# A change to a kernel

A Trainium2 kernel in raw Bass. Each change is traced through the code before it is run; then its result is given, and at the end why.

## The inputs

From the reference program:

~~~python
D_MODEL = 1024
BATCH = 1
SEQ = 512
DEPTH = 2
N_HEADS = 16
N_KV_GROUPS = 2
HEADS_PER_GROUP = N_HEADS // N_KV_GROUPS
HEAD_DIM = 64
N_KV_PARTS = 6
N_BRANCH = 3
L_CMP = 32
STRIDE_CMP = 16
L_SLC = 64
N_SEL = 16
WINDOW = 512
Q_CHUNK = 64
CONV_WIDTH = 31
FFN_HIDDEN = -(-(8 * D_MODEL) // (3 * 256)) * 256
EPS = 1e-6
NEG = -1e30
FORCE = 1e9
CHUNK = 64
N_MEM = 256
A_GROUPS = 4
A_GROUP_DIM = 128
A_WIDTH = A_GROUPS * A_GROUP_DIM
A_BLOCK = 128
FOX_HEADS = 8
FOX_HEAD_DIM = 64
FOX_WIDTH = FOX_HEADS * FOX_HEAD_DIM
Q_BLOCK = 128
POOL_WINDOWS = (2, 4, 8, 16)
POOL_GROUP_DIM = 128
POOL_WIDTH = len(POOL_WINDOWS) * POOL_GROUP_DIM
CONV_WIDTH_2 = 512
CONV_K = 3
MIX_WIDTH = 1024
EVEN_IN = 2 * A_WIDTH + 3 * FOX_WIDTH + FOX_HEADS
ODD_IN = POOL_WIDTH + 3 * CONV_WIDTH_2
XA_HEADS = 4
XA_HEAD_DIM = 128
XA_WIDTH = XA_HEADS * XA_HEAD_DIM
D_FF = -(-(8 * D_MODEL) // (3 * 256)) * 256
N_EVEN = (DEPTH + 1) // 2
N_ODD = DEPTH // 2
_drawn_inputs = setup_inputs
def setup_inputs(seed=0):
    out = dict(first_inputs(seed))
    for name, value in second_inputs(seed + 1).items():
        if name != "x":
            out[name + "_2"] = value
    return out
def setup_inputs(seed=0):
    import zlib
    import numpy as np
    out = dict(_drawn_inputs(seed))
    spreads = {}
    factors = {'a_ln_b': 2.719,
     'cmp_pos_k': 8.0,
     'b_norm': 3.994,
     'g_xa_2': 8.0,
     'g_mem_2': 5.565,
     'xa_gq_2': 8.0,
     'xa_gk_2': 8.0,
     'e_g_qn_2': 6.368,
     'e_g_kn_2': 5.733,
     'o_s_pool_2': 3.029}
    for name, (base, spread) in spreads.items():
        noise = np.random.default_rng([zlib.crc32(name.encode()), seed]).standard_normal(out[name].shape)
        drawn = base * np.exp(spread * noise) if base else spread * noise
        out[name] = __import__('jax').numpy.asarray(drawn.astype(out[name].dtype))
    for name, factor in factors.items():
        out[name] = (out[name] * factor).astype(out[name].dtype)
    return out
~~~

## The kernel

This version passes the check below. Parts that the changes do not touch are left out, as marked.

~~~python
from contextlib import ExitStack
import numpy as np
import concourse.bass as bass
from concourse import mybir
F32 = mybir.dt.float32
FR = mybir.dt.float32r
ALU = mybir.AluOpType
ACT = mybir.ActivationFunctionType
AXX = mybir.AxisListType.X
P = 128
S = 512
NT = S // P
D = 1024
KD = D // P
F = 2816
KF = F // P
HALF = 64
HEADS = 16
FOX = 8
XAH = 4
MEM = 256
TAPS = 31
NCMP = 31
LCMP = 32
STRIDE = 16
EPS = 1e-6
NEG = -1e30
BIG = 3e38
# ... lines 29 to 33 left out
RING_BANKS = 4
# ... lines 35 to 49 left out
    def __init__(self, sem):
        self.sem, self.total = sem, 0
    def reserve(self, n):
        base = self.total
        self.total += n
        return base
def after(eng, signal, value):
    if isinstance(value, int) and value <= 0:
        return
    eng.wait_ge(signal.sem, value)
# ... lines 60 to 70 left out
        self.at = 16512
# ... lines 72 to 84 left out
        self.ssq = self.place("ssq", [P, S])
        self.square_at = self.at
        self.square = self.place("square", [P, 2, S])
        self.pre = self.place("pre", [P, 2, S])
        self.up_at = self.at
        self.up = self.place("up", [P, 2, S])
        self.cols = self.place("cols", [P, NCOLS + KD])
        self.sq = {n: self.place(n, [P, P]) for n in SQUARES}
        self.small = self.place("small", [P, 256])
        self.eps = self.place("eps", [P, 1])
        self.arena0 = self.at
        self.at += ARENA * 1024
        self.psum = ctx.enter_context(nc.psum_tensor("psum", [P, 8, S], F32))
# ... lines 98 to 101 left out
        self.banks_freed = self.flag("banks_freed")
# ... lines 103 to 106 left out
    def place(self, name, shape, dtype=F32, offset=None):
# ... lines 108 to 113 left out
        return self.nc.alloc_sbuf_tensor_at(name, shape, dtype, offset=offset)
    def arena(self, name, kib, shape, dtype=F32):
        return self.place(name, shape, dtype, offset=int(self.arena0 + kib * 1024))
    def flag(self, name):
        if name not in self.flags:
            self.flags[name] = Signal(self.ctx.enter_context(self.nc.semaphore(name)))
        return self.flags[name]
    def col(self, name, i=0):
        return self.cols[:, bass.ds(AT[name] + i, 1)]
# ... lines 123 to 159 left out
    def gpsimd(self, pool):
        pass
    def scalar(self, act):
        pass
    def vector(self, dve):
        pass
    def tensor(self, pe):
        pass
# ... lines 168 to 180 left out
    def gpsimd(self, pool):
        c = self.c
        pool.memset(c.eps[:], EPS).then_inc(self.eps_set.sem, 1)
        for k, n in enumerate(SQUARES):
            pool.dma_start(c.sq[n][:], c.dram["squares"][k]).then_inc(c.consts.sem, 16)
    def scalar(self, act):
        act.sem_inc(self.c.weights_high.sem, SLOTS)
        act.wait_ge(self.cols_in.sem, 16)
        act.wait_ge(self.eps_set.sem, 1)
# ... lines 190 to 194 left out
        fn, mix, both = (slice(AT[n], AT[n] + KD) for n in ("final_norm", "g_mix", "fn_mix"))
        dve.tensor_tensor(cols[:, both], cols[:, fn], cols[:, mix], ALU.mult).then_inc(self.gains_merged.sem, 1)
    def tensor(self, pe):
        pe.sem_inc(self.c.panels_used.sem, SLOTS)
class FirstPanels(Stage):
    def __init__(self, c):
        self.c = c
    def scalar(self, act):
        for n in range(SLOTS, 2 * SLOTS):
            self.c.split_high(act, n, 1, n)
        act.wait_ge(self.c.consts.sem, 16 * len(SQUARES))
    def vector(self, dve):
        for n in range(SLOTS, 2 * SLOTS):
            self.c.split_low(dve, n, 1, n)
        dve.wait_ge(self.c.consts.sem, 16 * len(SQUARES))
    def tensor(self, pe):
        pe.wait_ge(self.c.consts.sem, 16 * len(SQUARES))
class Prepare(Stage):
    def __init__(self, c, gain, norm=None):
        self.c, self.gain, self.norm = c, gain, norm
        self.high, self.ready = c.flag("x_high"), c.flag("x_ready")
        self.high0, self.ready0 = self.high.reserve(KD), self.ready.reserve(KD)
# ... lines 217 to 263 left out
    def __init__(self, c, source, now=False):
        self.c, self.source, self.now, self.step = c, source, now, 0
        c.last_norm = self
        self.stat, self.root, self.done = c.flag("stat"), c.flag("root_s"), c.flag("rstd_s")
# ... lines 268 to 292 left out
    def tensor(self, pe):
        if self.now:
            self.sums(pe)
            self.along(pe)
    def scalar(self, act):
        c = self.c
        act.wait_ge(self.stat.sem, self.stat0 + 1)
        after(act, self.done, self.done0)
        c.nc.scalar.activation(c.root_tok[:], c.psum[:, 5, 0:NT], ACT.Sqrt, bias=c.eps[:]).then_inc(self.root.sem, 1)
# ... lines 302 to 313 left out
        self.stat, self.root, self.done = c.flag("stat"), c.flag("root_s"), c.flag("rstd_s")
        self.spread = c.flag("rstd_spread")
        self.stat0, self.root0, self.first = self.stat.reserve(1), self.root.reserve(2), self.done.reserve(6)
        self.done0 = self.first + 4
        self.spread0 = self.spread.reserve(1)
        self.scaled = c.flag("x_scaled")
# ... lines 320 to 336 left out
        for bank, r in ((self.BANK, self.one), (4, c.rstd_tok)):
# ... lines 338 to 367 left out
    def __init__(self, c, weights, pairs, source, norm, hidden=None, conv=None):
        self.c, self.weights, self.pairs, self.source, self.norm = c, weights, pairs, source, norm
        self.hidden, self.conv, self.taps = hidden, conv, None
        self.panel0, self.product0 = c.take_panels(2 * pairs), c.take_products(2 * pairs)
        self.gated = c.flag("gated")
        self.made = c.flag("made")
        self.high = c.flag("hidden_high")
        self.ready = c.flag("hidden_ready")
# ... lines 376 to 463 left out
    def __init__(self, c, weights, act_parts, source, cuts, pack, gain, bias=None, last=False, weighted=False):
        self.c, self.weights, self.parts, self.source = c, weights, act_parts, source
        self.weighted = weighted
        self.cuts, self.pack, self.gain, self.bias, self.last = cuts, pack, gain, bias, last
        self.norm = c.last_norm
        self.per = KD * len(cuts) // pack
        self.panel0, self.product0 = c.take_panels(self.per), c.take_products(KD)
# ... lines 471 to 475 left out
        self.high, self.ready = c.flag("x_high"), c.flag("x_ready")
# ... lines 477 to 497 left out
        repeat(sp, self.turns, turn, straight=self.last)
# ... lines 499 to 523 left out
        repeat(pe, self.turns, turn, straight=self.last)
# ... lines 525 to 552 left out
        repeat(pool, self.turns, turn, straight=self.weighted)
# ... lines 554 to 571 left out
        repeat(act, self.turns, turn, straight=self.last or self.weighted)
# ... lines 573 to 597 left out
        repeat(dve, self.turns, turn, straight=self.last)
class Store(Stage):
    def __init__(self, c, source):
        self.c, self.source = c, source
        self.out_done = c.flag("out_done")
# ... lines 603 to 609 left out
    def __init__(self, eng, signal):
        self.eng, self.flag = eng, signal
    def link(self, ins):
        ins.then_inc(self.flag.sem, 1)
        self.flag.total += 1
        self.eng.wait_ge(self.flag.sem, self.flag.total)
class Convolution(Stage):
    PAIRS, SHARED, WHOLE = ((0, 1), (2, 3), (4, 5)), (4, 5), (6, 7)
# ... lines 618 to 623 left out
        self.parts = (c.arena("conv_high", 34, [P, KD, S], FR), c.arena("conv_low", 50, [P, KD, S], FR))
        self.diag = c.arena("tap_diagonals", 34, [P, 2 * self.SLOTS_OF_TAPS, P], FR)
        self.wide = (c.arena("conv_in_high", 66, [P, 4, PAD + S], FR),
                     c.arena("conv_in_low", 75, [P, 4, PAD + S], FR))
        self.sq = c.arena("conv_square", 66, [P, 4, S])
# ... lines 629 to 642 left out
        self.high, self.ready = c.flag("conv_high_s"), c.flag("conv_ready")
        self.ready0 = 0
# ... lines 645 to 652 left out
        for _ in range(count):
# ... lines 654 to 671 left out
        c, first = self.c, AT["dw_w"] + 4 * TAPS
        act.activation(self.w_high[:], c.cols[:, first:first + 4 * TAPS], ACT.Copy).then_inc(self.w_rounded.sem, 1)
    def split_taps_low(self, dve):
        c, first = self.c, AT["dw_w"] + 4 * TAPS
# ... lines 676 to 688 left out
        for _ in range(count):
# ... lines 690 to 787 left out
    def __init__(self, c, buffer, width, signal):
        self.buffer, self.width, self.done = buffer, width, c.flag(signal)
    def gpsimd(self, pool):
        pool.memset(self.buffer[:, :, 0:self.width], 0.0).then_inc(self.done.sem, 1)
class Project(Stage):
    def __init__(self, c, weights, count, parts, source, norm, dest, scale=None, func=None, pad=0, first=0):
        self.c, self.weights, self.count, self.parts, self.source = c, weights, count, parts, source
        self.norm, self.dest, self.scale, self.func, self.pad, self.first = norm, dest, scale, func, pad, first
        self.panel0, self.product0 = c.take_panels(count), c.take_products(count)
# ... lines 797 to 853 left out
    def __init__(self, c, weights, parts, source, dest, tiles_=NT, norm=None, func=None):
        self.c, self.weights, self.parts, self.source = c, weights, parts, source
        self.dest, self.tiles, self.norm, self.func = dest, tiles_, norm, func
        self.panel0, self.product0 = c.take_panels(4), c.take_products(4)
# ... lines 858 to 907 left out
    def __init__(self, sums):
        self.sums = sums
    def scalar(self, act):
        self.sums.square_all(act)
# ... lines 912 to 914 left out
        self.c, self.tiles, self.heads, self.width, self.held_until = c, tiles, heads, width, wait
# ... lines 916 to 918 left out
        self.squares, self.stat = c.flag("hn_square"), c.flag("hn_stat")
        self.root, self.done = c.flag("hn_root"), c.flag("hn_inverse")
        self.s0, self.t0 = self.squares.reserve(n), self.stat.reserve(n)
        self.r0, self.d0 = self.root.reserve(1), self.done.reserve(1)
# ... lines 923 to 938 left out
    def scalar(self, act):
        c = self.c
        act.wait_ge(self.stat.sem, self.t0 + len(self.tiles))
        act.activation(self.r[:], c.psum[:, 7, 0:len(self.tiles) * self.nt * self.heads], ACT.Sqrt,
                       bias=c.eps[:]).then_inc(self.root.sem, 1)
    def vector(self, dve):
        dve.wait_ge(self.root.sem, self.r0 + 1)
        dve.reciprocal(self.r[:], self.r[:]).then_inc(self.done.sem, 1)
# ... lines 947 to 949 left out
        self.spread, self.done = c.flag("hn_spread"), c.flag("hn_done")
        self.wide = c.flag("hn_wide")
# ... lines 952 to 983 left out
    def __init__(self, c, source, count, parts, first, waits):
        self.c, self.from_, self.count, self.parts, self.first, self.waits = c, source, count, parts, first, waits
        self.turned, self.high = c.flag("o_turned"), c.flag("o_high")
        self.ready = c.flag("o_ready")
        self.t0, self.h0, self.r0 = self.turned.reserve(count), self.high.reserve(count), self.ready.reserve(count)
# ... lines 989 to 1010 left out
class KeysValues(Stage):
# ... lines 1012 to 1014 left out
        self.panel0, self.product0 = c.take_panels(self.PARTS), c.take_products(self.PARTS)
        c.take_products(2)
        self.parts = (c.arena("xb_high", 0, [P, KD, S], FR), c.arena("xb_low", 16, [P, KD, S], FR))
        self.cmp = c.arena("kv_cmp", 56, [P, 2, S])
        self.keys = c.arena("keys", 60, [P, 4, S])
        self.values = c.arena("values", 68, [P, 2, NT, P])
# ... lines 1021 to 1063 left out
    def low(self, dve, m):
# ... lines 1065 to 1069 left out
    def vector(self, dve):
        c = self.c
        dve.wait_ge(self.norm.done.sem, self.norm.done0 + 2)
        for j in range(self.PARTS):
# ... lines 1074 to 1077 left out
            elif j % 2 == 0:
                b = j // 2 - 1
                dve.tensor_tensor(self.keys[0:64, 2 * b, :], bank[0:64], c.rstd[0:64, :], ALU.mult).then_inc(
# ... lines 1081 to 1089 left out
        dve.sem_inc(c.banks_freed.sem, 2)
        self.low(dve, 6)
        self.low(dve, 7)
    def gpsimd(self, pool):
        c = self.c
        for b in range(2):
            pool.wait_ge(self.written.sem, b + 1)
            pool.wait_ge(c.banks_freed.sem, self.product0 + 3 + 2 * b)
            pool.dma_start(self.keys[64:128, 2 * b, :], self.keys[0:64, 2 * b, :]).then_inc(self.key_copies.sem, 16)
            pool.dma_start(self.keys[0:64, 2 * b + 1, :], self.keys[64:128, 2 * b + 1, :]).then_inc(
                self.key_copies.sem, 16)
class CompressBlocks(Stage):
    def __init__(self, comp):
        self.comp = comp
    def gpsimd(self, pool):
        self.comp.load(pool)
    def vector(self, dve):
        self.comp.blocks(dve)
class Compress(Stage):
    def __init__(self, c, kv):
        self.c, self.kv = c, kv
        self.w1 = c.arena("phi_w1", 32, [P, 2, LCMP * HALF])
        self.blk = c.arena("cmp_blocks", 48, [P, 2, LCMP, 32])
# ... lines 1113 to 1120 stand in the diff
    def load(self, pool):
        c = self.c
        pool.wait_ge(c.banks_freed.sem, self.kv.source.product0 + KD)
        for t, n in ((self.w1, "phi_w1"), (self.pos, "cmp_pos"), (self.w2, "phi_w2")):
            pool.dma_start(t[:], c.dram[n]).then_inc(self.loaded.sem, 16)
        pool.wait_ge(self.blocked.sem, 4)
        pool.memset(self.kc[:], 0.0).then_inc(self.cleared.sem, 1)
        pool.memset(self.vc[:], 0.0).then_inc(self.cleared.sem, 1)
    def blocks(self, dve):
        c = self.c
        dve.wait_ge(self.loaded.sem, 48)
        dve.wait_ge(c.banks_freed.sem, self.kv.product0 + 2)
        for j in range(2):
            v = self.kv.cmp[:, j, :].rearrange("p (n l) -> p l n", l=STRIDE)
            for h in range(2):
                dve.tensor_tensor(self.blk[:, j, h * STRIDE:(h + 1) * STRIDE, 0:NCMP], v[:, :, h:h + NCMP],
                                  self.pos[:, j, h * STRIDE:(h + 1) * STRIDE].rearrange(
                                      "p (l a) -> p l a", a=1).to_broadcast([P, STRIDE, NCMP]),
                                  ALU.add).then_inc(self.blocked.sem, 1)
    def vector(self, dve):
        c = self.c
# ... lines 1142 to 1148 stand in the diff
                q = slice(32 * h, 32 * h + NCMP)
                dve.tensor_copy(self.vc[q, g, h * HALF:(h + 1) * HALF],
                                c.psum[q, 7 - 3 * g, h * HALF:(h + 1) * HALF]).then_inc(self.kept.sem, 1)
    def scalar(self, act):
        act.wait_ge(self.hidden.sem, 1)
        act.activation(self.hid[:, :, 0:NCMP], self.c.psum[:, 4, 0:64].rearrange("p (a n) -> p a n", a=2)[:, :, 0:NCMP],
                       ACT.Silu).then_inc(self.silued.sem, 1)
    def tensor(self, pe):
        c = self.c
        halves = [slice(0, 64), slice(64, 128)]
        for j in range(2):
            pe.wait_ge(self.blocked.sem, 2 * j + 2)
            for l in range(LCMP):
                for q in halves:
                    mm = pe.matmul(c.psum[q, 4, j * 32:j * 32 + NCMP], self.w1[q, j, l * HALF:(l + 1) * HALF],
                                   self.blk[q, j, l, 0:NCMP], start=(l == 0), stop=(l == LCMP - 1),
                                   skip_group_check=True)
        mm.then_inc(self.hidden.sem, 1)
        pe.wait_ge(self.silued.sem, 1)
        pe.wait_ge(self.gates.kept.sem, 1)
# ... lines 1169 to 1174 left out
        for g, q in enumerate(halves):
            for h in range(4):
                mm = pe.matmul(c.psum[32 * h:32 * h + NCMP, 7 - 3 * g, h * HALF:(h + 1) * HALF],
                               self.hid[q, 1, 0:NCMP], self.w2[q, 1, :], start=True, stop=True,
                               skip_group_check=True)
        mm.then_inc(self.mapped.sem, 1)
class Gates(Stage):
    N = 3 * HEADS
    def __init__(self, c, source, norm):
# ... lines 1184 to 1191 left out
    def tensor(self, pe):
# ... lines 1193 to 1206 left out
        mm.then_inc(self.turned.sem, 1)
    def scalar(self, act):
        c = self.c
        c.ahead(c.split_high, act, self.panel0, 0, 0, 1)
        act.wait_ge(c.banks_freed.sem, self.product0 + 1)
        act.activation(c.pre[0:self.N, 0, :], c.pre[0:self.N, 0, :], ACT.Sigmoid).then_inc(self.done.sem, 1)
    def vector(self, dve):
# ... lines 1214 to 1216 left out
        dve.tensor_tensor(c.pre[n, 0, :], c.psum[n, self.product0 % RING_BANKS, :], c.rstd[n, :],
                          ALU.mult).then_inc(c.banks_freed.sem, 1)
        dve.wait_ge(c.banks_freed.sem, self.product0 + 1)
        dve.sem_inc(c.banks_freed.sem, 3)
        c.ahead(c.split_low, dve, self.panel0, 0, 0, 1)
        dve.wait_ge(self.turned.sem, 1)
        dve.tensor_copy(self.gates[:], c.psum[:, 5, 0:256].rearrange("p (i n) -> p i n", i=NT)[:, :, 0:self.N]
                        ).then_inc(self.kept.sem, 1)
# ... lines 1225 to 1240 stand in the diff
        pool.wait_ge(self.comp.hidden.sem, 1)
# ... lines 1242 to 1337 stand in the diff
            yield h, slice(64 * h, 64 * h + 64), slice(64 - 64 * h, 128 - 64 * h)
    def scalar(self, act):
        act.wait_ge(self.c.banks_freed.sem, self.project.product0 + KD)
        for h, own, _ in self.rows():
            act.activation(self.twice[h][own], self.q[own], ACT.Copy).then_inc(self.high_done.sem, 1)
    def vector(self, dve):
        for h, own, _ in self.rows():
            dve.wait_ge(self.high_done.sem, h + 1)
            dve.tensor_tensor(self.low[own], self.q[own], self.twice[h][own].bitcast(F32), ALU.subtract).then_inc(
                self.low_done.sem, 1)
    def gpsimd(self, pool):
        for h, own, other in self.rows():
# ... lines 1350 to 1365 stand in the diff
    def vector(self, dve):
        for k in range(4):
            keys = self.kv.keys[:, k, :]
            dve.wait_ge(self.high.sem, k + 1)
            dve.tensor_tensor(self.odd[0:64, k, :], keys[0:64], self.odd[0:64, k, :].bitcast(F32),
# ... lines 1371 to 1376 stand in the diff
    LAG = 4
    def __init__(self, c, name, kind, q, tiles_, where, **more):
        self.c, self.kind, self.q, self.tiles, self.more = c, kind, q, tiles_, more
        self.branches = 2 if kind == "sparse" else 1
        self.units = [(h, b, i) for h in range(2) for b in range(self.branches) for i in range(NT)]
        self.U = len(self.units)
        a = where
        self.scores_sb = [c.arena(f"{name}_sc{k}", a[0] + 2 * k, [P, S]) for k in range(self.RING)]
# ... lines 1385 to 1404 left out
    def v(self, signal, it, u):
        return self.b0[signal] + u + 1 + self.U * it
# ... lines 1407 to 1413 left out
    def small(self, k, u):
        return self.c.small[:, 16 * k + u % self.U:16 * k + u % self.U + 1]
    def tensor(self, pe):
        c, U, ring = self.c, self.U, self.RING
        sparse = self.kind == "sparse"
        self.more["wait_tensor"](pe)
        def body(it, groups, steps, first):
            for s in steps:
# ... lines 1422 to 1433 left out
                if u < U and (u >= 0 or not first):
                    h, b, i = self.units[u % U]
                    pair = it * P - (P if u < 0 else 0)
# ... lines 1437 to 1575 left out
    def __init__(self, c, items, wait, signal):
        self.c, self.items, self.held_until = c, items, wait
        self.done = c.flag(signal)
        self.d0 = self.done.total
        self.done.reserve(16 * len(items))
    def value(self):
        return self.d0 + 16 * len(self.items)
    def gpsimd(self, pool):
        self.held_until(pool)
        for dst, src in self.items:
            pool.dma_start(dst, src).then_inc(self.done.sem, 16)
# ... lines 1587 to 1623 left out
    def gpsimd(self, pool):
        pool.wait_ge(self.us.norm.stat.sem, self.us.norm.stat0 + 1)
        pool.wait_ge(self.loads.done.sem, self.loads.value())
        pool.memset(self.w[64:128, :, 0:64], 0.0).then_inc(self.masked.sem, 1)
    def scalar(self, act):
        c = self.c
        for g in range(4):
            act.wait_ge(self.made.sem, g + 1)
            act.activation(self.parts[0][:, g, :], c.up[:, g % 2, :], ACT.Copy).then_inc(self.high.sem, 1)
# ... lines 1633 to 1717 left out
    def __init__(self, c, lf):
        self.c, self.lf = c, lf
# ... lines 1720 to 1751 left out
    def gpsimd(self, pool):
        pool.memset(self.t[0][:, 0:self.W], 0.0).then_inc(self.pads.sem, 1)
        pool.memset(self.t[1][:, 0:self.W], 0.0).then_inc(self.pads.sem, 1)
# ... lines 1755 to 1774 left out
    def __init__(self, c, hgg, project, pads):
        self.c, self.hgg, self.project, self.pads = c, hgg, project, pads
        self.xg = c.arena("pool_xg", 65, [P, 4, 2 + S])
        self.chain = c.flag("vector_chain")
    def gpsimd(self, pool):
        pool.memset(self.xg[:, :, 0:2], 0.0).then_inc(self.pads.sem, 1)
# ... lines 1781 to 1833 left out
    def __init__(self, mem):
        self.mem = mem
    def gpsimd(self, pool):
        self.mem.load(pool)
# ... lines 1838 to 1889 left out
    def __init__(self, c, weights, mem, dest):
        self.c, self.weights, self.mem, self.dest = c, weights, mem, dest
        self.panel0, self.product0 = c.take_panels(4), c.take_products(4)
# ... lines 1893 to 1910 left out
    def scalar(self, act):
        for j in range(4):
            self.c.ahead(self.c.split_high, act, self.panel0, j, 0, 4)
# ... lines 1914 to 1920 left out
class MemoryAttention(Stage):
    SCALE = 1.0 / float(np.sqrt(P))
# ... lines 1923 to 2011 left out
    def low(self, dve, h):
# ... lines 2013 to 2016 left out
class From:
    def __init__(self, ready, ready0):
        self.ready, self.ready0 = ready, ready0
def plan(c):
    stages = []
    def add(stage):
        stages.append(stage)
        return stage
# ... lines 2025 to 2028 left out
    def memory_attention(layer, free, w_out, mixer_parts, source):
        mem = Memory(c, layer, free, source)
        add(MemoryLoad(mem))
        res = add(Residual(c, w_out, mixer_parts, source, [KD], 1, ("g_xa", KD * layer)))
# ... lines 2033 to 2038 left out
        keys = add(MemoryKeys(c, f"xa_wk{layer}", mem, mk))
# ... lines 2040 to 2043 left out
        rows = [c.pre[:, 0, :], c.pre[:, 1, :], c.up[:, 0, :], c.up[:, 1, :]]
        qsum = HeadSums(c, f"xq_rms{layer}", [q[:, h, :] for h in range(XAH)], 1, S, queries, rows)
        rows = [c.square[:, k // 2, k % 2 * MEM:(k % 2 + 1) * MEM] for k in range(XAH)]
# ... lines 2047 to 2055 left out
        def normed(eng):
            eng.wait_ge(hn.done.sem, hn.d0 + XAH)
            eng.wait_ge(c.banks_freed.sem, keys.product0 + XAH + RING_BANKS)
        att = add(MemoryAttention(c, layer, q, mk, mv, parts, normed))
        res = add(Residual(c, f"xa_wo{layer}", parts, att, [XAH], 2, ("g_ffn", KD * layer)))
# ... lines 2061 to 2071 left out
    res = add(Residual(c, "pw2", conv.parts, conv, [KD], 1, ("ffn_norm", 0), bias="pw2_b"))
    norm = add(Norm(c, res))
    res = feed_forward("ffn_in0", "ffn_out0", res, norm, ("kv_norm", 0))
    norm = add(Norm(c, res))
    kv = add(KeysValues(c, res, norm))
    comp = Compress(c, kv)
    add(CompressBlocks(comp))
    q = c.arena("queries", 72, [P, KD, S])
    qp = add(Project(c, "w_q", KD, kv.parts, kv, norm, q, scale=0.125))
# ... lines 2081 to 2111 stand in the diff
    parts = (c.arena("ey_high", 0, [P, KD, S], FR), c.arena("ey_low", 16, [P, KD, S], FR))
    u, v = c.arena("u", 32, [P, 4, S]), c.arena("v", 40, [P, NT, 512])
    ws, gv, bs = c.arena("w_s", 48, [P, 4, P]), c.arena("g_v", 50, [P, 512]), c.arena("b_s", 52, [P, 4, P])
    qk, vv = c.arena("fox_qk", 54, [P, 8, S]), c.arena("fox_v", 70, [P, NT, 512])
    tri = c.arena("tri", 84, [P, S])
    bf, mask = c.place("b_f", [P, FOX]), c.place("mask", [P, P])
    hidden_read = res.product0 + KD
# ... lines 2119 to 2138 left out
    rows = [c.pre[:, 0, :], c.pre[:, 1, :], c.up[:, 0, :], c.up[:, 1, :], c.square[:, 0, :], c.square[:, 1, :],
# ... lines 2140 to 2155 left out
    att = add(CausalAttention(c, "fox", "fox", qk[:, 0:4, :], 4, (borrowed + 8, borrowed + 16, (78, 80, 82, 84)), keys=qk[:, 4:8, :], values=vv,
# ... lines 2157 to 2159 left out
    split = add(Split(c, o, 4, parts, 4, lambda pe: pe.wait_ge(att.added.sem, fox_done)))
    res, norm = memory_attention(0, lambda pool: pool.wait_ge(att.added.sem, fox_done), "e_w_out", parts,
                                 From(split.ready, split.r0 - 4))
    res = feed_forward("ffn2_in0", "ffn2_out0", res, norm, ("g_mix", KD))
# ... lines 2164 to 2213 left out
def rows(w, per=2):
    k, n = w.shape
    return w.reshape(k // P // per, per, P, n).transpose(0, 2, 1, 3).reshape(k // P // per, P, per * n)
# ... lines 2217 to 2297 left out
def kernel(**inputs):
# ... lines 2299 to 2302 left out
    dram = {n: nc.dram_tensor(n, a.shape, mybir.dt.from_np(a.dtype), kind="ExternalInput").ap()
            for n, a in arrays.items()}
    dram["out"] = nc.dram_tensor("out", [KD, P, S], F32, kind="ExternalOutput").ap()
# ... lines 2306 to 2308 left out
~~~

## The check

Each version is built for the chip and then run in the instruction-level simulator with its race detector on. The run must end, and the outputs must be finite and agree with the reference within bounds. A version can fail by a data race, a semaphore race, a deadlock, NaN or inf, wrong values, a read of memory that it has not written, or a refusal by the build. The simulator fills memory that was never written with NaN and refuses most reads of bytes that still belong to an earlier tile.

## Change 1, to the kernel above

~~~diff
--- before.py
+++ after.py
@@ -1113,8 +1113,8 @@
         self.pos = c.place("cmp_pos", [P, 2, LCMP])
         self.w2 = c.place("phi_w2", [P, 2, HALF])
         self.vc = c.arena("cmp_values", 56, [P, 2, 4 * HALF])
-        self.kc = c.arena("cmp_keys", 58, [P, 2, 32])
-        self.hid = c.arena("cmp_hidden", 58.25, [P, 2, 32])
+        self.kc = c.arena("cmp_keys", 58, [P, 2, 64])
+        self.hid = c.arena("cmp_hidden", 58.5, [P, 2, 32])
         self.loaded, self.cleared = c.flag("phi_loaded"), c.flag("cmp_cleared")
         self.blocked, self.hidden, self.silued = c.flag("blocked"), c.flag("phi_hidden"), c.flag("phi_silu")
         self.mapped, self.kept = c.flag("phi_mapped"), c.flag("cmp_kept")
@@ -1142,7 +1142,9 @@
         dve.wait_ge(self.cleared.sem, 2)
         dve.wait_ge(self.mapped.sem, 1)
         for g in range(2):
-            dve.tensor_copy(self.kc[:, g, 0:NCMP], c.psum[:, 6 - g, 0:NCMP]).then_inc(self.kept.sem, 1)
+            for h in range(2):
+                q = slice(64 * h, 64 * h + 64)
+                dve.tensor_copy(self.kc[q, g, 32 * h:32 * h + NCMP], c.psum[q, 6 - g, 0:NCMP]).then_inc(self.kept.sem, 1)
         dve.wait_ge(self.mapped.sem, 2)
         for g in range(2):
             for h in range(4):
@@ -1225,16 +1227,13 @@
 class CompressedAttention(Stage):
     def __init__(self, c, q, kv, comp, gates, project):
         self.c, self.q, self.kv, self.comp, self.gates, self.project = c, q, kv, comp, gates, project
-        self.bias = c.arena("cmp_bias", 48, [P, NT, HEADS, 32])
-        self.o = c.arena("o", 32, [P, NT, D])
-        self.t = c.arena("cmp_scores", 0, [P, 2, 256])
-        self.prob = c.arena("cmp_probs", 8, [P, 4, 256])
-        self.pt = c.arena("cmp_probs_turned", 4, [P, 2, 256])
-        self.m = c.arena("cmp_small", 6, [P, 8, 32])
-        names = ("cs_loaded", "cs_scores", "cs_scored", "cs_exp", "cs_prob", "cs_turned", "cs_copied", "cs_out",
-                 "cs_kept")
-        (self.loaded, self.scores, self.scored, self.exped, self.probs, self.turned, self.copied, self.out,
-         self.kept) = [c.flag(n) for n in names]
+        self.bias = c.arena("cmp_bias", 38, [P, NT, HEADS, 32])
+        self.t = c.arena("cmp_scores", 48, [P, 2, NT, 8 * 32])
+        self.m = c.arena("cmp_small", 8, [P, 8, 32])
+        self.pt = c.arena("cmp_probs_turned", 30, [P, 4, S])
+        self.loaded, self.scores, self.added = c.flag("cs_loaded"), c.flag("cs_scores"), c.flag("cs_added")
+        self.scored, self.exped, self.probs = c.flag("cs_scored"), c.flag("cs_exp"), c.flag("cs_prob")
+        self.turned, self.copied = c.flag("cs_turned"), c.flag("cs_copied")
         self.chain = c.flag("vector_chain")
     def gpsimd(self, pool):
         c = self.c
@@ -1242,96 +1241,73 @@
         pool.dma_start(self.bias[:], c.dram["cmp_bias"]).then_inc(self.loaded.sem, 16)
     def tensor(self, pe):
         c = self.c
-        pe.wait_ge(self.comp.kept.sem, 10)
+        pe.wait_ge(self.comp.kept.sem, 12)
         pe.wait_ge(self.gates.turned.sem, 1)
         pe.wait_ge(self.gates.kept.sem, 1)
-        pe.wait_ge(c.banks_freed.sem, self.project.product0 + KD)
-        for s in range(8 + 3):
-            if s < 8:
-                g, i = divmod(s, NT)
-                after(pe, self.scored, s - 1)
-                for h in range(8):
-                    half = slice(64 * (h % 2), 64 * (h % 2) + 64)
-                    mm = pe.matmul(c.psum[:, 4 + h % 2 + 2 * (s % 2), h * 32:(h + 1) * 32],
-                                   self.q[half, 4 * g + h // 2, i * P:(i + 1) * P], self.comp.kc[half, g, :],
-                                   start=True, stop=True, skip_group_check=True)
-                mm.then_inc(self.scores.sem, 1)
-            u = s - 2
-            if 0 <= u < 8:
-                pe.wait_ge(self.probs.sem, u + 1)
-                after(pe, self.copied, u - 1)
-                for a in range(2):
-                    mm = pe.transpose(c.psum[:, 2 * (u % 2), a * P:(a + 1) * P], self.prob[:, u % 4, a * P:(a + 1) * P],
-                                      c.sq["ident"][:])
-                mm.then_inc(self.turned.sem, 1)
-            u = s - 3
-            if u >= 0:
-                pe.wait_ge(self.copied.sem, u + 1)
-                after(pe, self.kept, u - 1)
-                for a in range(2):
-                    mm = pe.matmul(c.psum[:, 1 + 2 * (u % 2), a * 256:(a + 1) * 256],
-                                   self.pt[:, u % 2, a * P:(a + 1) * P], self.comp.vc[:, u // NT, :], start=True,
-                                   stop=True, skip_group_check=True)
-                mm.then_inc(self.out.sem, 1)
+        pe.wait_ge(c.banks_freed.sem, self.gates.product0 + RING_BANKS)
+        for g in range(2):
+            for i in range(NT):
+                for h in range(4):
+                    at = 256 * (i % 2) + 64 * h
+                    mm = pe.matmul(c.psum[:, 2 * g + i // 2, at:at + 64], self.q[:, 4 * g + h, i * P:(i + 1) * P],
+                                   self.comp.kc[:, g, :], start=True, stop=True, skip_group_check=True)
+            mm.then_inc(self.scores.sem, 1)
+    def turn(self, pe, g):
+        c = self.c
+        pe.wait_ge(self.probs.sem, g + 1)
+        for a in range(2):
+            for i in range(NT):
+                mm = pe.transpose(c.psum[:, 4 + 2 * g + a, i * P:(i + 1) * P], self.t[:, g, i, a * P:(a + 1) * P],
+                                  c.sq["ident"][:])
+            mm.then_inc(self.turned.sem, 1)
     def scalar(self, act):
         act.preload_act_table(ACT.Exp)
-        for s in range(8 + 2):
-            if s < 8:
-                act.wait_ge(self.scored.sem, s + 1)
-                after(act, self.turned, s - 3)
-                act.activation(self.prob[:, s % 4, :], self.t[:, s % 2, :], ACT.Exp).then_inc(self.exped.sem, 1)
-            u = s - 2
-            if u >= 0:
-                act.wait_ge(self.turned.sem, u + 1)
-                after(act, self.out, u - 1)
-                act.activation(self.pt[:, u % 2, :], self.c.psum[:, 2 * (u % 2), 0:256], ACT.Copy).then_inc(
-                    self.copied.sem, 1)
+        for g in range(2):
+            act.wait_ge(self.scored.sem, g + 1)
+            act.activation(self.t[:, g], self.t[:, g], ACT.Exp).then_inc(self.exped.sem, 1)
+        for k in range(4):
+            act.wait_ge(self.turned.sem, k + 1)
+            act.activation(self.pt[:, k, :], self.c.psum[:, 4 + k, :], ACT.Copy).then_inc(self.copied.sem, 1)
     def vector(self, dve):
         self.ch = Chain(dve, self.chain)
         dve.wait_ge(self.loaded.sem, 16)
         dve.wait_ge(self.gates.kept.sem, 1)
-        for s in range(8 + 4):
-            if s < 8:
-                self.score(dve, s)
-            if 0 <= s - 1 < 8:
-                self.share(dve, s - 1)
-            u = s - 4
-            if u >= 0:
-                dve.wait_ge(self.out.sem, u + 1)
-                g, i = divmod(u, NT)
-                dve.tensor_copy(self.o[:, i, g * 512:(g + 1) * 512], self.c.psum[:, 1 + 2 * (u % 2), :]).then_inc(
-                    self.kept.sem, 1)
-    def heads(self, buffer):
-        return buffer.rearrange("p (h n) -> p h n", h=8)
-    def row(self, k, u):
-        return self.m[:, 4 * (u % 2) + k, 0:8]
-    def wide(self, k, u):
-        return self.row(k, u).rearrange("p (h a) -> p h a", a=1).to_broadcast([P, 8, 32])
-    def score(self, dve, u):
-        c, (g, i), t = self.c, divmod(u, NT), self.heads(self.t[:, u % 2, :])
-        dve.wait_ge(self.scores.sem, u + 1)
-        after(dve, self.exped, u - 1)
-        for a in range(2):
-            s = c.psum[:, 4 + a + 2 * (u % 2), 0:256].rearrange("p (h n) -> p h n", h=8)[:, a:8:2, :]
-            self.ch.link(dve.tensor_tensor(t[:, a:8:2, :], s, self.bias[:, i, 8 * g + a:8 * g + 8:2, :], ALU.add))
-        self.ch.link(dve.tensor_reduce(self.row(0, u), t, AXX, ALU.max))
-        dve.tensor_tensor(t, t, self.wide(0, u), ALU.subtract).then_inc(self.scored.sem, 1)
-    def share(self, dve, u):
-        c, (g, i), p = self.c, divmod(u, NT), self.heads(self.prob[:, u % 4, :])
-        dve.wait_ge(self.exped.sem, u + 1)
-        self.ch.link(dve.tensor_reduce(self.row(1, u), p, AXX, ALU.add))
-        self.ch.link(dve.reciprocal(self.row(2, u), self.row(1, u)))
-        self.ch.link(dve.tensor_tensor(self.row(3, u), self.row(2, u), self.gates.gates[:, i, 8 * g:8 * g + 8],
+        for g in range(2):
+            self.score(dve, g)
+        for g in range(2):
+            self.share(dve, g)
+    def rows(self, g):
+        return self.t[:, g].rearrange("p i (h n) -> p (i h) n", h=8)
+    def small(self, k, g):
+        return self.m[:, 4 * g + k, :]
+    def wide(self, k, g):
+        return self.small(k, g).rearrange("p (h a) -> p h a", a=1).to_broadcast([P, 32, 32])
+    def score(self, dve, g):
+        c = self.c
+        dve.wait_ge(self.scores.sem, g + 1)
+        self.ch.link(dve.tensor_tensor(self.t[:, g], c.psum[:, 2 * g:2 * g + 2, :].rearrange(
+            "p b (i n) -> p (b i) n", i=2), self.bias[:, :, 8 * g:8 * g + 8, :].rearrange("p i h n -> p i (h n)"),
+            ALU.add))
+        dve.sem_inc(self.added.sem, 1)
+        self.ch.link(dve.tensor_reduce(self.small(0, g), self.rows(g), AXX, ALU.max))
+        dve.tensor_tensor(self.rows(g), self.rows(g), self.wide(0, g), ALU.subtract).then_inc(self.scored.sem, 1)
+    def share(self, dve, g):
+        c = self.c
+        dve.wait_ge(self.exped.sem, g + 1)
+        self.ch.link(dve.tensor_reduce(self.small(1, g), self.rows(g), AXX, ALU.add))
+        self.ch.link(dve.reciprocal(self.small(2, g), self.small(1, g)))
+        self.ch.link(dve.tensor_tensor(self.small(3, g).rearrange("p (i h) -> p i h", i=NT),
+                                       self.small(2, g).rearrange("p (i h) -> p i h", i=NT),
+                                       self.gates.gates[:, :, 8 * g:8 * g + 8], ALU.mult))
+        self.ch.link(dve.tensor_scalar(self.small(3, g)[:, 0:8], self.small(3, g)[:, 0:8], c.col("seen"), None,
                                        ALU.mult))
-        if i == 0:
-            self.ch.link(dve.tensor_scalar(self.row(3, u), self.row(3, u), c.col("seen"), None, ALU.mult))
-        dve.tensor_tensor(p, p, self.wide(3, u), ALU.mult).then_inc(self.probs.sem, 1)
+        dve.tensor_tensor(self.rows(g), self.rows(g), self.wide(3, g), ALU.mult).then_inc(self.probs.sem, 1)
 class StackQueries(Stage):
     def __init__(self, c, q, project):
         self.c, self.q, self.project = c, q, project
         self.twice = (c.place("queries_even", [P, KD, S], FR, offset=c.xh_at),
                       c.place("queries_odd", [P, KD, S], FR, offset=c.xl_at))
-        self.low = c.arena("queries_low", 12, [P, KD, S])
+        self.low = c.arena("queries_low", 12, [P, KD, S], FR)
         self.high_done, self.low_done, self.copied = c.flag("q_high"), c.flag("q_low"), c.flag("q_copied")
     def rows(self):
         for h in range(2):
@@ -1350,16 +1326,17 @@
             pool.wait_ge(self.high_done.sem, h + 1)
             pool.dma_start(self.twice[h][other], self.twice[h][own]).then_inc(self.copied.sem, 16)
 class StackKeys(Stage):
-    def __init__(self, c, kv, after_stage):
-        self.c, self.kv, self.after = c, kv, after_stage
+    def __init__(self, c, kv, gates):
+        self.c, self.kv, self.gates = c, kv, gates
         self.even = c.arena("keys_even", 60, [P, 4, S], FR)
-        self.odd = c.arena("keys_odd", 48, [P, 4, S], FR)
+        self.odd = c.arena("keys_odd", 0, [P, 4, S], FR)
         self.high, self.done = c.flag("k_high"), c.flag("k_stacked")
     def scalar(self, act):
         act.wait_ge(self.kv.key_copies.sem, 64)
-        act.wait_ge(self.after.kept.sem, 8)
+        act.wait_ge(self.gates.turned.sem, 1)
         for k in range(4):
             act.activation(self.odd[:, k, :], self.kv.keys[:, k, :], ACT.Copy).then_inc(self.high.sem, 1)
+    def evens(self, act):
         for k in range(4):
             act.wait_ge(self.done.sem, 2 * k + 1)
             act.activation(self.even[0:64, k, :], self.kv.keys[0:64, k, :], ACT.Copy).then_inc(self.high.sem, 1)
@@ -1371,6 +1348,190 @@
                               ALU.subtract).then_inc(self.done.sem, 1)
             dve.tensor_tensor(self.even[64:128, k, :], keys[64:128], self.odd[64:128, k, :].bitcast(F32),
                               ALU.subtract).then_inc(self.done.sem, 1)
+class EvenKeys(Stage):
+    def __init__(self, keys):
+        self.keys = keys
+    def scalar(self, act):
+        self.keys.evens(act)
+class BranchAttention(Stage):
+    ROUNDS, SETS, TURNED, RING, BIASES = 4 * KD, 4, 2, 8, 3
+    ORDER, LAID = (3, 2, 0, 1), (0, 1, 3, 2)
+    TURN_LAG, OUT_LAG = 2, 3
+    def __init__(self, c, stacked, keys, kv, comp, cmp_att, gates, distance, dist):
+        self.c, self.stacked, self.keys, self.kv, self.comp = c, stacked, keys, kv, comp
+        self.cmp, self.gates, self.distance, self.dist = cmp_att, gates, distance, dist
+        wide = [c.place("probs_a", [P, 1024], offset=c.square_at), c.place("probs_b", [P, 1024], offset=c.up_at),
+                c.arena("probs_c", 48, [P, 1024]), c.arena("probs_d", 52, [P, 1024])]
+        second = [c.arena(f"probs_second{k}", 8 + k, [P, 256]) for k in range(self.SETS)]
+        self.p = [(w[:, 896:1024], s[:], w[:, 512:896], w[:, 0:512]) for w, s in zip(wide, second)]
+        turned = [c.arena(f"probs_turned{k}", 38 + 5 * k, [P, 1280]) for k in range(self.TURNED)]
+        self.pt = [(t[:, 0:512], t[:, 512:896], t[:, 896:1152], t[:, 1152:1280]) for t in turned]
+        self.biases = (c.pre[:, 0, :], c.pre[:, 1, :], c.ssq[:])
+        self.parts = (c.arena("o_high", 72, [P, KD, S], FR), stacked.low)
+        r = self.ROUNDS
+        names = (("at_staged", HEADS), ("at_scores", 3 * r), ("at_scored", 4 * r), ("at_probs", 4 * r),
+                 ("at_coef", 2 * r), ("at_fox", 4 * r), ("at_turned", 3 * r), ("at_copied", 3 * r), ("at_added", r),
+                 ("at_out", r), ("o_high", KD), ("o_ready", KD))
+        (self.biased, self.scores, self.scored, self.probs, self.coef, self.scaled, self.turned, self.copied,
+         self.first, self.out, self.high, self.ready) = [c.flag(n) for n, _ in names]
+        assert all(c.flag(n).reserve(count) == 0 for n, count in names)
+        self.ready0 = 0
+    def head(self, n):
+        return 2 * (n // 4) + n % 2
+    def branch(self, n):
+        return n % 4 // 2
+    def scored_at(self, n, i):
+        return 4 * n + self.ORDER.index(i) + 1
+    def score_bank(self, i):
+        c = self.c
+        return (c.psum[:, 1, 384:512], c.psum[:, 2, 0:256], c.psum[:, 1, 0:384], c.psum[:, 0, :])[i]
+    def turn_bank(self, t):
+        c = self.c
+        return (c.psum[:, 3, :], c.psum[:, 4, 0:384], c.psum[:, 5, 0:256], c.psum[:, 4, 384:512])[t]
+    def stat(self, k, n):
+        at = 32 * k + 4 * (n % self.RING)
+        return self.c.small[:, at:at + 4]
+    def gpsimd(self, pool):
+        c = self.c
+        pool.wait_ge(self.dist.done.sem, self.dist.value())
+        for k in range(self.BIASES):
+            self.slope(pool, k)
+        for n in range(self.ROUNDS):
+            if n >= 2 and self.head(n) != self.head(n - 1) and n % 4 >= 2 and self.head(n) + self.BIASES < HEADS:
+                self.slope(pool, self.head(n) + self.BIASES)
+            for i in self.ORDER:
+                p = self.p[n % self.SETS][i]
+                pool.wait_ge(self.coef.sem, 2 * n + 2)
+                pool.tensor_scalar(p, p, self.stat(3, n)[:, i:i + 1], None, ALU.mult).then_inc(self.scaled.sem, 1)
+    def slope(self, pool, head):
+        if head >= self.BIASES:
+            last = 4 * ((head - self.BIASES) // 2) + 2 + (head - self.BIASES) % 2
+            pool.wait_ge(self.scored.sem, 4 * last + 4)
+        pool.tensor_scalar(self.biases[head % self.BIASES], self.distance[:], self.c.col("slopes", head), None,
+                           ALU.mult).then_inc(self.biased.sem, 1)
+    def tensor(self, pe):
+        pe.wait_ge(self.stacked.copied.sem, 32)
+        pe.wait_ge(self.stacked.low_done.sem, 2)
+        pe.wait_ge(self.keys.high.sem, 8)
+        pe.wait_ge(self.keys.done.sem, 8)
+        pe.wait_ge(self.kv.copied.sem, 2)
+        pe.wait_ge(self.cmp.added.sem, 2)
+        for s in range(self.ROUNDS + self.OUT_LAG):
+            if s < self.ROUNDS:
+                self.score(pe, s)
+            if s < 2:
+                self.cmp.turn(pe, s)
+            if 0 <= s - self.TURN_LAG < self.ROUNDS:
+                self.turn(pe, s - self.TURN_LAG)
+            if 0 <= s - self.OUT_LAG:
+                self.weigh(pe, s - self.OUT_LAG)
+    def score(self, pe, n):
+        c, h, b, pair = self.c, n % 2, self.branch(n), n // 4
+        g, own = pair // 4, slice(64 * h, 64 * h + 64)
+        keys = (self.keys.even, self.keys.odd)[h][:, 2 * b + g, :]
+        for i in self.ORDER:
+            out, t, width = self.score_bank(i), slice(i * P, (i + 1) * P), (i + 1) * P
+            if n >= 1 and i != 0:
+                pe.wait_ge(self.scored.sem, self.scored_at(n - 1, {3: 3, 2: 0, 1: 1}[i]))
+            pe.matmul(out, self.stacked.twice[h][:, pair, t], keys[:, 0:width], start=True, stop=False,
+                      skip_group_check=True)
+            mm = pe.matmul(out, self.stacked.low[own, pair, t], keys[own, 0:width], start=False, stop=True,
+                           skip_group_check=True)
+            if i != 2:
+                mm.then_inc(self.scores.sem, 1)
+    def turn(self, pe, n):
+        c = self.c
+        if n == 0:
+            pe.wait_ge(self.cmp.copied.sem, 4)
+        pe.wait_ge(self.scaled.sem, 4 * n + 4)
+        for t in self.LAID:
+            out = self.turn_bank(t)
+            if t == 0:
+                after(pe, self.first, n)
+            elif t != 3:
+                after(pe, self.copied, 3 * (n - 1) + self.LAID.index(t) + (t == 1))
+            for i in range(t, NT):
+                mm = pe.transpose(out[:, (i - t) * P:(i - t + 1) * P], self.p[n % self.SETS][i][:, t * P:(t + 1) * P],
+                                  c.sq["ident"][:])
+            if t != 1:
+                mm.then_inc(self.turned.sem, 1)
+    def weigh(self, pe, n):
+        c, h, b, pair = self.c, n % 2, self.branch(n), n // 4
+        g, own = pair // 4, slice(64 * h, 64 * h + 64)
+        acc = c.psum[:, 6 + pair % 2, :]
+        if n % 4 == 0:
+            after(pe, self.ready, pair - 1)
+            at = slice(P * (pair % 2), P * (pair % 2) + P)
+            pe.matmul(acc, self.comp.vc[:, g, at], self.cmp.pt[:, pair // 2, :], start=True, stop=False,
+                      skip_group_check=True)
+        for t in self.LAID:
+            if t == 0:
+                pe.wait_ge(self.first.sem, n + 1)
+            else:
+                pe.wait_ge(self.copied.sem, 3 * n + self.LAID.index(t))
+            mm = pe.matmul(acc[own, t * P:S], self.kv.values[:, b, t, 64 * g:64 * g + 64], self.pt[n % self.TURNED][t],
+                           start=False, stop=(n % 4 >= 2 and t == self.LAID[-1]), skip_group_check=True)
+        mm.then_inc(self.out.sem, 1)
+    def scalar(self, act):
+        act.preload_act_table(ACT.Exp)
+        for s in range(self.ROUNDS + self.TURN_LAG):
+            if s < self.ROUNDS:
+                for i in self.ORDER:
+                    p = self.p[s % self.SETS][i]
+                    act.wait_ge(self.scored.sem, self.scored_at(s, i))
+                    act.activation(p, p, ACT.Exp, bias=self.stat(0, s)[:, i:i + 1], scale=-1.0,
+                                   accum_out=self.stat(1, s)[:, i:i + 1]).then_inc(self.probs.sem, 1)
+            n = s - self.TURN_LAG
+            if n >= 0:
+                for t in self.LAID[1:]:
+                    act.wait_ge(self.turned.sem, 3 * n + {1: 2, 3: 2, 2: 3}[t])
+                    after(act, self.out, n - self.TURNED + 1)
+                    act.activation(self.pt[n % self.TURNED][t], self.turn_bank(t), ACT.Copy).then_inc(
+                        self.copied.sem, 1)
+            n = s - self.OUT_LAG
+            if n >= 0 and n % 4 == 3:
+                self.keep_high(act, n // 4)
+        self.keep_high(act, KD - 1)
+    def keep_high(self, act, pair):
+        act.wait_ge(self.out.sem, 4 * pair + 4)
+        act.activation(self.parts[0][:, pair, :], self.c.psum[:, 6 + pair % 2, :], ACT.Copy).then_inc(self.high.sem, 1)
+    def vector(self, dve):
+        c = self.c
+        dve.wait_ge(self.cmp.probs.sem, 2)
+        for s in range(self.ROUNDS + self.OUT_LAG):
+            if s < self.ROUNDS:
+                self.bias_and_max(dve, s)
+            if 0 <= s - 1 < self.ROUNDS:
+                n = s - 1
+                dve.wait_ge(self.probs.sem, 4 * n + 4)
+                dve.reciprocal(self.stat(2, n), self.stat(1, n)).then_inc(self.coef.sem, 1)
+                dve.wait_ge(self.coef.sem, 2 * n + 1)
+                column = (self.branch(n) + 1) * HEADS + self.head(n)
+                dve.tensor_tensor(self.stat(3, n), self.stat(2, n), self.gates.gates[:, :, column], ALU.mult).then_inc(
+                    self.coef.sem, 1)
+            n = s - self.TURN_LAG
+            if 0 <= n < self.ROUNDS:
+                dve.wait_ge(self.turned.sem, 3 * n + 1)
+                after(dve, self.out, n - self.TURNED + 1)
+                dve.tensor_copy(self.pt[n % self.TURNED][0], self.turn_bank(0)).then_inc(self.first.sem, 1)
+            n = s - self.OUT_LAG
+            if n >= 0 and n % 4 == 3:
+                pair = n // 4
+                dve.wait_ge(self.high.sem, pair + 1)
+                dve.tensor_tensor(self.parts[1][:, pair, :], c.psum[:, 6 + pair % 2, :],
+                                  self.parts[0][:, pair, :].bitcast(F32), ALU.subtract).then_inc(self.ready.sem, 1)
+    def bias_and_max(self, dve, n):
+        head = self.head(n)
+        for i in self.ORDER:
+            width = (i + 1) * P
+            if n % 4 < 2:
+                dve.wait_ge(self.biased.sem, head + 1)
+            after(dve, self.turned, 3 * (n - self.SETS) + 3)
+            dve.wait_ge(self.scores.sem, 3 * n + {3: 1, 2: 2, 0: 2, 1: 3}[i])
+            dve.tensor_copy(self.stat(4, n)[:, i:i + 1], self.c.eps[:])
+            dve.tensor_tensor_reduce(self.p[n % self.SETS][i], self.score_bank(i),
+                                     self.biases[head % self.BIASES][:, S - width:S], -1.0, BIG, ALU.add, ALU.min,
+                                     self.stat(0, n)[:, i:i + 1]).then_inc(self.scored.sem, 1)
 class CausalAttention(Stage):
     RING, PROBS = 4, 8
     SCORE_BANKS, TURN_BANKS = (4, 5, 6, 3), (7, 0)
@@ -2081,31 +2242,17 @@
     gates = add(Gates(c, kv, norm))
     stacked = add(StackQueries(c, q, qp))
     comp.gates = gates
+    keys = add(StackKeys(c, kv, gates))
     add(comp)
+    add(EvenKeys(keys))
     cmp_att = add(CompressedAttention(c, q, kv, comp, gates, qp))
     distance = c.arena("distance", 28, [P, S])
     def gates_done(pool):
         pool.wait_ge(gates.turned.sem, 1)
     dist = add(Loads(c, [(distance[:], c.dram["distance"])], gates_done, "distance_in"))
-    def wait_tensor(pe):
-        pe.wait_ge(cmp_att.kept.sem, 8)
-        pe.wait_ge(keys.high.sem, 8)
-        pe.wait_ge(keys.done.sem, 8)
-        pe.wait_ge(kv.copied.sem, 2)
-    def wait_scalar(act):
-        act.wait_ge(dist.done.sem, dist.value())
-        act.wait_ge(stacked.copied.sem, 32)
-        act.wait_ge(stacked.low_done.sem, 2)
-        act.wait_ge(cmp_att.kept.sem, 8)
-    keys = add(StackKeys(c, kv, cmp_att))
-    att = add(CausalAttention(c, "sparse", "sparse", stacked.low, KD, (0, 72, (8, 10, 30, 56)), keys=(keys.even, keys.odd),
-                              twice=stacked.twice, values=kv.values,
-                              distance=distance, gates=gates.gates, out=cmp_att.o, wait_tensor=wait_tensor,
-                              wait_scalar=wait_scalar, wait_vector=lambda dve: None))
-    done = att.v(att.added, KD - 1, att.U - 1)
-    parts = (c.arena("o_high", 0, [P, KD, S], FR), c.arena("o_low", 16, [P, KD, S], FR))
-    split = add(Split(c, cmp_att.o, KD, parts, 0, lambda pe: pe.wait_ge(att.added.sem, done)))
-    res = add(Residual(c, "w_o", parts, From(split.ready, split.r0), [KD], 1, ("ffn_norm", KD)))
+    att = add(BranchAttention(c, stacked, keys, kv, comp, cmp_att, gates, distance, dist))
+    parts = att.parts
+    res = add(Residual(c, "w_o", parts, From(att.ready, att.ready0), [KD], 1, ("ffn_norm", KD)))
     norm = add(Norm(c, res))
     res = start = feed_forward("ffn_in1", "ffn_out1", res, norm, ("fn_mix", 0), weighted=True)
     norm = add(DoubleNorm(c, res))
~~~

### Trace

1. Hunks in order.
- `Compress.__init__`: `kc` widens to [P,2,64] at 58 KiB; `hid` moves to 58.5.
- `Compress.vector`: four key copies in place of two, on `kept`.
- `CompressedAttention`: `bias` at 38, `t` at 48, `m` at 8, `pt` at 30; scores in banks 0 to 3, transposes in banks 4 to 7; new `cs_added`; `o` removed.
- `StackQueries.low` becomes FR.
- `StackKeys`: `odd` moves to arena 0, waits on `gates.turned`; `evens` is split out as `EvenKeys`.
- `BranchAttention`: new; score banks 0 to 2, turn banks 3 to 5, accumulators 6 and 7, twelve semaphores, `parts` = (`o_high` at 72, `stacked.low`).
- `plan`: new stage order; the sparse `CausalAttention` and `Split` go, with their waits.

2. `kc` holds 2×64×4 = 512 bytes, 58 to 58.5 KiB, and `hid` follows. `kept` counts 4 + 8 = 12, equal to `pe.wait_ge(self.comp.kept.sem, 12)`. `kc` is block diagonal over the memset zeros, so head 2h+a lands at column 64h+32a, the `(h n)` layout of `bias`.

3. Is `bias` (38 to 46 KiB) loaded over live `w1` (32 to 48)? The load follows `pool.wait_ge(self.comp.hidden.sem, 1)`, raised by the last matmul that reads `w1`. `t` (48 to 56) covers `blk`; its first write waits on `scores`, behind `kept` 12. `pt` (30 to 38) is written after `cmp.turned`, later still. `m` at 8 and `odd` at 0 lie over `xb_high`; both follow waits on the gates semaphores, and the Gates matmuls themselves are left out.

4. Does the new semaphore set build? `assert all(c.flag(n).reserve(count) == 0 ...)` needs each name unreserved. `o_high` and `o_ready` are also the names used by `Split`; the earlier `Split` is removed and the fox `Split` is built afterwards, reserving from 8. The names `at_*` may also be taken by `CausalAttention`, whose flag lines are left out.

5. Operands. `low` is written by VectorE as FR and used as the stationary operand against FR keys. The GpSimd `tensor_scalar` calls touch SBUF only (`p`, `small`, `biases`, `distance`, `cols`). `tensor_tensor_reduce` has one PSUM input. In `weigh`, `acc[own, t*P:S]` has width 512, 384, 256, 128 for t = 0 to 3, and `pt[t]` has the same widths. `stat(4, n)` reaches column 128+28+4 = 160 of 256. `turned` takes 38 to 48 KiB. Whether the builder accepts these forms is not in the printed lines.

6. `scores` counts 3 per round (i = 3, 0, 1). VectorE waits 3n+1 for i=3, 3n+2 for i=2 and i=0, 3n+3 for i=1. The Trainium skill, "TensorE: Matmul & The Clock Gate", states that matmuls complete in program order, so the i=0 increment covers i=2. Bank 1 holds both i=2 and i=0: round n's i=2 write waits `scored_at(n-1, 0)` = 4(n-1)+3, after both reads. For n=1 the waits are 1, 3, 4.

7. Turn banks. `turned` counts t = 0, 3, 2. ScalarE reads bank 4 (t=1, t=3) at 3n+2, after both writes. Round n's t=1 write waits `copied` 3(n-1)+2, both bank 4 copies; t=2 waits 3(n-1)+3; t=0 waits `first` n. For n=0 the wait `cmp.copied` 4 frees banks 4 to 7, and bank 3 is free by `cmp.added` 2.

8. Deadlock through `slope`? At n=2, head(2)=0 and head(1)=1, so `slope(3)` waits `scored` 12. VectorE issues round 2 at s=2 before `coef` of round 1, needing `biased` 1 and `scores` 7 to 9; TensorE issues `score(2)` before `turn(0)`. At n=3 `slope(4)` waits 16. At n=6 `slope(5)` overwrites bias 2 after `scored` 28, round 6, the last reader of head 2. Head 3 is needed at n=5 and was made at n=2. The last is n=26, head 12, `slope(15)`: 16 increments in all, no cycle there.

9. Rings. `p` set n%4 is rewritten after `turned` 3(n-4)+3. `pt` slot n%2 is rewritten after `out` n-1, the `weigh` of round n-2. At n=0 that wait is void, and `pt[0]` at 38 to 43 covers `bias`, whose reads ended by `cmp.added` 2, which TensorE waited on before `turn(0)`. Sets 2 and 3 cover `cmp.t`; round 2's write waits `scores` 7, issued after `cmp.turn` 0 and 1. `o_high` overwrites `q` only after `out` 4. `ready` overwrites `low[:, pair]` after `high`, behind the scores of that pair.

10. `keep_high` on ScalarE. The loop runs `range(self.ROUNDS + self.TURN_LAG)`, s = 0 to 33, so `n = s - self.OUT_LAG` reaches 30. It meets n%4 == 3 at n = 3, 7, ..., 27: pairs 0 to 6. The trailing call gives pair 7. `high` totals 8, as reserved. At s=6 it waits `out` 4; `weigh(3)` needs `copied` 12, issued at s=5, and `first` 4 from VectorE at s=5. ScalarE and VectorE read bank 6 in turn through `high`.

11. Accumulation. `start=True` at n%4 == 0 writes the whole bank over 128 partitions; later matmuls add with `start=False`. The reuse of bank 6 by pair 2 waits `ready` 1. Head 2·pair+h sits at rows (2(pair%2)+h)·32 of `cmp.pt[:, pair//2]`, and `vc[:, g, at]` selects those rows. The signs agree: out is −(s+bias), the minimum is −max, and Exp with scale −1 gives exp(s+bias−max). Whether the left-out `distance` carries the causal mask is not shown.

12. The added line `dve.tensor_copy(self.stat(4, n)[:, i:i + 1], self.c.eps[:])` has no `then_inc`, and nothing reads row 4. Does it overlap another access? It writes column 128+4(n%8)+i. Rounds n and n+8 write the same column from VectorE. Between them VectorE waits on `coef`, raised by its own later instructions, and on `scores`, which chains through `scored` of the following reduce. The Trainium skill, "PSUM — Partial Sum Buffer", calls the VectorE queue strict FIFO; its read-after-write warning does not apply, as no read follows. A later `CausalAttention` uses `small(k, u)` at 16k+u, many stage waits afterwards. `eps` was set at the start.

13. `stat(0, n)` is read by ScalarE after `scored`; `stat(1, n)` by VectorE after `probs` 4n+4; `stat(3, n)` by GpSimd after `coef` 2n+2. Each ring of 8 is covered by the `turned` wait of step 9. GpSimd's in-place scaling follows `coef`, hence the Exp. `biases` in `pre` follow `gates.turned` through `dist`; the last reader of `ssq` and `square` lies in left-out lines.

14. Weighing: no printed count, bank or buffer fails. Doubts that remain are builder acceptance of the new operands and the left-out lines. The riskiest new access is the TensorE rewrite of shared bank 1, closed by `pe.wait_ge(self.scored.sem, self.scored_at(n - 1, {3: 3, 2: 0, 1: 1}[i]))`. The version is expected to pass.

Verdict before the run: it passes the check (chance of passing: 57 in 100).

### Result

The version passed the check. It also gave the right result on a Trainium2 chip.

## Why change 1 passed

A near version failed with a data race:

~~~text
PsumBankConflict: PSUM bank conflict (core 0): DVE READ(psum) and the earlier PE WRITE(psum) both use PSUM bank 1, partitions 0-31, and nothing orders them: the earlier instruction is PE instruction #3051 and engine DVE is only synchronized with PE instructions through #3048.
Prior Instruction I-11786 :  PE Matmult out=[dt.float32@psum_set+896:[[4096, 128], [1, 128]]] in=[dt.float32r@keys_even_101_set:[[2048, 128], [1, 128]], dt.float32r@queries_even_98_set:[[4096, 128], [1, 128]]] start_tensor_calc=True stop_tensor_calc=False tile_size=(128, 128) tile_position=(0, 0) 
[cut]
~~~

From that version to this one (the hunks that bear on the fault; 5 others are left out):

~~~diff
--- before.py
+++ after.py
@@ -1356,5 +1356,5 @@
 class BranchAttention(Stage):
     ROUNDS, SETS, TURNED, RING, BIASES = 4 * KD, 4, 2, 8, 3
-    ORDER = (3, 2, 1, 0)
+    ORDER, LAID = (3, 2, 0, 1), (0, 1, 3, 2)
     TURN_LAG, OUT_LAG = 2, 3
     def __init__(self, c, stacked, keys, kv, comp, cmp_att, gates, distance, dist):
@@ -1383,12 +1383,10 @@
     def scored_at(self, n, i):
         return 4 * n + self.ORDER.index(i) + 1
-    def score_bank(self, n, i):
-        c = self.c
-        return (c.psum[:, 1, 384:512], c.psum[:, 2, 256 * (n % 2):256 * (n % 2) + 256], c.psum[:, 1, 0:384],
-                c.psum[:, 0, :])[i]
-    def turn_bank(self, n, t):
-        c = self.c
-        return (c.psum[:, 3, :], c.psum[:, 4, 0:384], c.psum[:, 5, 256 * (n % 2):256 * (n % 2) + 256],
-                c.psum[:, 4, 384:512])[t]
+    def score_bank(self, i):
+        c = self.c
+        return (c.psum[:, 1, 384:512], c.psum[:, 2, 0:256], c.psum[:, 1, 0:384], c.psum[:, 0, :])[i]
+    def turn_bank(self, t):
+        c = self.c
+        return (c.psum[:, 3, :], c.psum[:, 4, 0:384], c.psum[:, 5, 0:256], c.psum[:, 4, 384:512])[t]
     def stat(self, k, n):
         at = 32 * k + 4 * (n % self.RING)
@@ -1433,26 +1431,29 @@
         keys = (self.keys.even, self.keys.odd)[h][:, 2 * b + g, :]
         for i in self.ORDER:
-            out, t, width = self.score_bank(n, i), slice(i * P, (i + 1) * P), (i + 1) * P
-            if n >= 1:
-                pe.wait_ge(self.scored.sem, self.scored_at(n - 1, i))
+            out, t, width = self.score_bank(i), slice(i * P, (i + 1) * P), (i + 1) * P
+            if n >= 1 and i != 0:
+                pe.wait_ge(self.scored.sem, self.scored_at(n - 1, {3: 3, 2: 0, 1: 1}[i]))
             pe.matmul(out, self.stacked.twice[h][:, pair, t], keys[:, 0:width], start=True, stop=False,
                       skip_group_check=True)
-            pe.matmul(out, self.stacked.low[own, pair, t], keys[own, 0:width], start=False, stop=True,
-                      skip_group_check=True).then_inc(self.scores.sem, 1)
+            mm = pe.matmul(out, self.stacked.low[own, pair, t], keys[own, 0:width], start=False, stop=True,
+                           skip_group_check=True)
+            if i != 2:
+                mm.then_inc(self.scores.sem, 1)
     def turn(self, pe, n):
         c = self.c
         if n == 0:
             pe.wait_ge(self.cmp.copied.sem, 4)
-        for t in range(NT):
-            out = self.turn_bank(n, t)
+        pe.wait_ge(self.scaled.sem, 4 * n + 4)
+        for t in self.LAID:
+            out = self.turn_bank(t)
             if t == 0:
-                pe.wait_ge(self.scaled.sem, 4 * n + 4)
                 after(pe, self.first, n)
-            else:
-                after(pe, self.copied, 3 * (n - 1) + t)
+            elif t != 3:
+                after(pe, self.copied, 3 * (n - 1) + self.LAID.index(t) + (t == 1))
             for i in range(t, NT):
                 mm = pe.transpose(out[:, (i - t) * P:(i - t + 1) * P], self.p[n % self.SETS][i][:, t * P:(t + 1) * P],
                                   c.sq["ident"][:])
-            mm.then_inc(self.turned.sem, 1)
+            if t != 1:
+                mm.then_inc(self.turned.sem, 1)
     def weigh(self, pe, n):
         c, h, b, pair = self.c, n % 2, self.branch(n), n // 4
@@ -1525,8 +1527,8 @@
             if n % 4 < 2:
                 dve.wait_ge(self.biased.sem, head + 1)
-            after(dve, self.turned, 4 * (n - self.SETS) + 4)
-            dve.wait_ge(self.scores.sem, 4 * n + self.ORDER.index(i) + 1)
+            after(dve, self.turned, 3 * (n - self.SETS) + 3)
+            dve.wait_ge(self.scores.sem, 3 * n + {3: 1, 2: 2, 0: 2, 1: 3}[i])
             dve.tensor_copy(self.stat(4, n)[:, i:i + 1], self.c.eps[:])
-            dve.tensor_tensor_reduce(self.p[n % self.SETS][i], self.score_bank(n, i),
+            dve.tensor_tensor_reduce(self.p[n % self.SETS][i], self.score_bank(i),
                                      self.biases[head % self.BIASES][:, S - width:S], -1.0, BIG, ALU.add, ALU.min,
                                      self.stat(0, n)[:, i:i + 1]).then_inc(self.scored.sem, 1)
~~~

The weakest place is PSUM bank 1, which `score_bank` shares between tile i=2 (`0:384`) and tile i=0 (`384:512`). The deciding rule is in the Trainium skill, "PSUM — Partial Sum Buffer": two engines collide on one bank and quadrant even at disjoint columns. The message applies the same rule.

The near version had `ORDER = (3, 2, 1, 0)` and one `scores` increment per tile. Nothing ordered VectorE's read of a bank 1 tile against the same round's i=0 write. The message names that write: offset 896 = 512 + 384, `start_tensor_calc=True`. VectorE was synchronized through #3048 and the write is #3051. That fits the second i=2 matmul, the two i=1 matmuls, then the first i=0 matmul. The i=0 read waited for its own matmuls, so the unordered reader is the i=2 `tensor_tensor_reduce`.

Here `ORDER` is `(3, 2, 0, 1)` and `if i != 2:` drops the i=2 increment. `dve.wait_ge(self.scores.sem, 3 * n + {3: 1, 2: 2, 0: 2, 1: 3}[i])` then holds both bank 1 reads until the i=0 matmuls end. In the other direction, the next round's i=2 write waits `scored_at(n - 1, 0)`, after both reads.

The trace in hindsight. Step 6 decided it: both bank 1 reads wait 3n+2, and the waits 1, 3, 4 for n=1 recount correctly. Step 14 quoted the TensorE wait across rounds, while the near version's race lay within a round and is closed by the `scores` wait.

Step 12 is false in "its read-after-write warning": the page cited in that step does not hold that warning. The step's conclusion stands, since between the writes of rounds n and n+8 VectorE waits on `coef`, raised by its own later instructions.

Step 9 left out `probs_second0` overwriting `m` at 8 KiB, ordered by `dve.wait_ge(self.cmp.probs.sem, 2)`.

Steps 3, 4, 5, 11 and 13 rested on left-out lines or builder behaviour. The pass settles the flag assert, operand acceptance and the mask for these inputs.

To carry over. When a change packs two matmul outputs into one PSUM bank and quadrant, check that each VectorE or ScalarE read of either output waits for the last matmul of that round into the bank, or that the later matmul waits for the read, and that the next round's first write waits for both reads; disjoint columns do not separate them.
